# A change to a kernel

A Trainium2 kernel in Tile. Each change is traced through the code before it is run; then its result is given, and at the end why.

## The inputs

From the reference program:

~~~python
D_MODEL = 1024
BATCH = 1
SEQ = 512
DEPTH = 2
CHUNK = 64
EPS = 1e-6
HEAD_DIM = 64
H_A = D_MODEL // (2 * HEAD_DIM)
A_PREV_CHUNKS = 8
MAX_REL_DIST = 256
H_B = D_MODEL // (2 * HEAD_DIM)
H_B_KV = H_B // 4
B_WINDOW = 128
B_PREV_CHUNKS = B_WINDOW // CHUNK
ATTN_PROJ = 3 * H_A * HEAD_DIM + H_B * HEAD_DIM + 2 * H_B_KV * HEAD_DIM
D_INNER = 2 * D_MODEL
SSM_HEAD_DIM = 64
SSM_HEADS = D_INNER // SSM_HEAD_DIM
SSM_GROUPS = 4
SSM_STATE = 128
SSM_CONV = 4
SSD_CHUNK = 64
SSM_CONV_CH = D_INNER + 2 * SSM_GROUPS * SSM_STATE
SSM_PROJ = D_INNER + SSM_CONV_CH + SSM_HEADS
D_FF = ((8 * D_MODEL // 3 + 127) // 128) * 128
FFN_CONV = 3
N_A_LAYERS = DEPTH // 2
N_B_LAYERS = DEPTH - N_A_LAYERS
CONV_WIDTH = 31
DIFF_HEADS = 8
DIFF_HEAD_DIM = 64
DIFF_V_DIM = 2 * DIFF_HEAD_DIM
ROT_DIM = DIFF_HEAD_DIM // 4
ROPE_THETA = 500000.0
Q_BLOCK = 128
MEM_TOKENS = 256
MEM_HEADS = 4
MEM_HEAD_DIM = D_MODEL // MEM_HEADS
FFN_HIDDEN = -(-(8 * D_MODEL) // (3 * 256)) * 256
def setup_inputs(seed=0):
    out = dict(first_inputs(seed))
    for name, value in second_inputs(seed + 1).items():
        if name != "x":
            out[name + "_2"] = value
    return out
def setup_inputs(seed=0):
    import zlib
    import numpy as np
    out = dict(_drawn_inputs(seed))
    spreads = {}
    factors = {'q_norm_a': 7.153,
     'k_norm_a': 7.672,
     'q_norm_b': 5.0,
     'k_norm_b': 4.255,
     'ffn_conv_b': 3.245,
     'norm_mix_2': 5.823,
     'norm_mem_2': 8.0,
     'norm_ffn_2': 4.509,
     'norm_final_2': 25.63,
     'conv_b_pw1_2': 8.0,
     'conv_b_dw_2': 4.812,
     'conv_ln_g_2': 4.957,
     'conv_ln_b_2': 8.0,
     'conv_b_pw2_2': 5.491,
     'kv_norm_2': 6.828,
     'diff_lambda_q1_2': 3.634,
     'diff_lambda_k1_2': 7.067,
     'diff_lambda_k2_2': 7.846,
     'diff_subln_g_2': 170.124,
     'sinks': 64.0}
    for name, (base, spread) in spreads.items():
        noise = np.random.default_rng([zlib.crc32(name.encode()), seed]).standard_normal(out[name].shape)
        drawn = base * np.exp(spread * noise) if base else spread * noise
        out[name] = __import__('jax').numpy.asarray(drawn.astype(out[name].dtype))
    for name, factor in factors.items():
        out[name] = (out[name] * factor).astype(out[name].dtype)
    return out
~~~

## The kernel

This version passes the check below. Parts that the changes do not touch are left out, as marked.

~~~python
import math
from contextlib import ExitStack
import numpy as np
import concourse.bass as bass
import concourse.tile as tile
from concourse import mybir
F32 = mybir.dt.float32
F32R = mybir.dt.float32r
I32 = mybir.dt.int32
AF = mybir.ActivationFunctionType
ALU = mybir.AluOpType
AX = mybir.AxisListType
PSUM = bass.MemoryType.PSUM
P = 128
T = 512
D = 1024
KD = D // P
FF = 2816
KF = FF // P
MT = 256
NEG = -1.0e30
LAMBDA_INIT = 0.8 - 0.6 * math.exp(-0.3)
_PRM = [
# ... lines 24 to 28 left out
    ("b_pw2", 8), ("lam", 256), ("subln", 1),
]
_OFF = {}
_n = 0
for _name, _c in _PRM:
    _OFF[_name] = _n
    _n += _c
NPRM = _n
_CST = [("ident", 128), ("tri", 128), ("dmask", 512), ("qsel", 64), ("invf", 1), ("sign", 1),
        ("ones", 128), ("bstrip", 8 * 256)]
_COFF = {}
_n = 0
for _name, _c in _CST:
    _COFF[_name] = _n
    _n += _c
NCST = _n
CST_KEEP = _COFF["bstrip"]
class WeightStream:
    def __init__(self, k, plan, ahead):
        self.k, self.plan, self.ahead = k, plan, ahead
        self.loaded = 0
        self.split = 0
        self.used = 0
        self.raw, self.ready = {}, {}
    def _load(self, upto):
        k = self.k
        while self.loaded < min(upto, len(self.plan)):
            key, src, kt, n, sp = self.plan[self.loaded]
            raw = k.wpool.tile([P, 1024], F32, tag="raw", name=f"raw{self.loaded}", bufs=k.RAW)
            k.nc.sync.dma_start(out=raw[:, : kt * n].rearrange("p (k n) -> p k n", n=n), in_=src)
            self.raw[self.loaded] = raw
            self.loaded += 1
    def _split(self, upto):
        k = self.k
        while self.split < min(upto, len(self.plan)):
            i = self.split
            key, src, kt, n, sp = self.plan[i]
            raw = self.raw.pop(i)
            m = kt * n
            if sp:
                hi = k.wpool.tile([P, 1024], F32R, tag="whi", name=f"whi{i}", bufs=k.SPL)
                lo = k.wpool.tile([P, 1024], F32R, tag="wlo", name=f"wlo{i}", bufs=k.SPL)
                k.nc.scalar.copy(out=hi[:, :m], in_=raw[:, :m])
                k.nc.vector.tensor_tensor(out=lo[:, :m], in0=raw[:, :m], in1=hi[:, :m].bitcast(F32), op=ALU.subtract)
                v = lambda t: t[:, :m].rearrange("p (k n) -> p k n", n=n)
                self.ready[i] = (v(hi), v(lo))
            else:
                self.ready[i] = (raw[:, :m].rearrange("p (k n) -> p k n", n=n), None)
            self.split += 1
    def get(self, key, ahead=None):
        i = self.used
        assert self.plan[i][0] == key, (self.plan[i][0], key)
        self.used += 1
        ahead = self.ahead if ahead is None else ahead
        self._load(i + 1 + ahead + 1)
        self._split(i + 1 + ahead)
        return self.ready.pop(i)
class K:
    RAW = 3
    SPL = 3
    FILL_LN = 24
    FILL_STEP = 2.8
    FILL_OFF = 35
    FILL_LEAD = 8
    LATE = 2
    SEG_ACT = ()
    POOL_CONV = (0, 3, 6)
    def __init__(self, ctx, tc, d, out, stop=None):
        self.ctx, self.tc, self.nc, self.d, self.out = ctx, tc, tc.nc, d, out
        self.stop = stop
        self.uid = 0
        tp = lambda **kw: ctx.enter_context(tc.tile_pool(**kw))
        self.cpool = tp(name="const", bufs=1)
        self.wpool = tp(name="weights", bufs=1)
        self.xpool = tp(name="resid", bufs=1)
        self.hpool = tp(name="h", bufs=1)
        self.tpool = tp(name="temps", bufs=2)
        self.ps = tp(name="psum", bufs=2, space=PSUM)
        self.acc_tags = ["acc", "tp", "o"]
        self.acc_i = 0
    def name(self, s):
        self.uid += 1
        return f"{s}_{self.uid}"
    def tmp(self, tag, shape=(P, T), dt=F32, bufs=None, pool=None):
        return (pool or self.tpool).tile(list(shape), dt, tag=tag, name=self.name(tag), bufs=bufs or 2)
    def bank(self, tag):
        return self.ps.tile([P, T], F32, tag=tag, name=self.name(tag), bufs=2)
    def acc(self):
        t = self.acc_tags[self.acc_i % len(self.acc_tags)]
        self.acc_i += 1
        return self.bank(t)
    def prm(self, name, i=0, n=1, rows=P):
        o = _OFF[name] + i
        return self.prm_t[:rows, o : o + n]
    def mm(self, out, lhsT, rhs, start, stop):
        self.nc.tensor.matmul(out=out, lhsT=lhsT, rhs=rhs, start=start, stop=stop)
    def tt(self, out, a, b, op, eng=None):
        (eng or self.nc.vector).tensor_tensor(out=out, in0=a, in1=b, op=op)
    def stt(self, out, a, s, b, op0, op1, eng=None):
        (eng or self.nc.vector).scalar_tensor_tensor(out=out, in0=a, scalar=s, in1=b, op0=op0, op1=op1)
    def ts(self, out, a, s1, op0, s2=None, op1=None, eng=None):
        e = eng or self.nc.vector
        if s2 is None:
            e.tensor_scalar(out=out, in0=a, scalar1=s1, scalar2=None, op0=op0)
        else:
            e.tensor_scalar(out=out, in0=a, scalar1=s1, scalar2=s2, op0=op0, op1=op1)
    def act(self, out, a, func, **kw):
        self.nc.scalar.activation(out=out, in_=a, func=func, **kw)
    def split(self, hi, lo, src):
        self.nc.scalar.copy(out=hi, in_=src)
        self.tt(lo, src, hi.bitcast(F32), ALU.subtract)
    def transpose(self, out, in_):
        n = in_.shape[0]
        self.nc.tensor.transpose(out, in_, self.ident[:n, :n])
    def rsqrt(self, out, v, shape, tag, pool=None):
        nc = self.nc
        s = self.tmp("rs_i" + tag, shape, I32, 1, pool)
        t = self.tmp("rs_t" + tag, shape, F32, 1, pool)
        self.ts(s, v.bitcast(I32), 1, ALU.logical_shift_right)
        self.ts(s, s, -1, ALU.mult, 1597463007, ALU.add)
        y = s.bitcast(F32)
        for it in range(3):
            self.stt(t, y, -0.5, y, ALU.mult, ALU.mult)
            self.tt(t, t, v, ALU.mult)
            self.stt(out, t, 1.5, y, ALU.add, ALU.mult)
            y = out
    def block(self, keys, hi, lo, kts, out, first=True, last=True, n=None):
        kk = 0
        tot = len(kts)
        for key in keys:
            whi, wlo = self.ws.get(key)
            for c in range(whi.shape[1]):
                k = kts[kk]
                self.mm(out, whi[:, c, :], hi[k], first and kk == 0, False)
                self.mm(out, whi[:, c, :], lo[k], False, False)
                self.mm(out, wlo[:, c, :], hi[k], False, last and kk == tot - 1)
                kk += 1
        assert kk == tot
    def proj(self, name, j, hi, lo, pt=None):
        pt = self.acc() if pt is None else pt
        self.block([(name, j)], hi, lo, list(range(len(hi))), pt)
        return pt
    def proj2(self, a, b, hi, lo, tags=None, late=1):
        pts = [self.acc() if tags is None else self.bank(tags[i]) for i in range(2)]
        ws = [self.ws.get(a), self.ws.get(b, self.ws.ahead - 1)]
        n = len(hi)
        for ks in (range(n - late), range(n - late, n)):
            for pt, (whi, wlo) in zip(pts, ws):
                for k in ks:
                    self.mm(pt, whi[:, k, :], hi[k], k == 0, False)
                    self.mm(pt, whi[:, k, :], lo[k], False, False)
                    self.mm(pt, wlo[:, k, :], hi[k], False, k == n - 1)
        return pts
    def proj_tok(self, name, half, hi, lo, evac):
        pts = [self.bank(t) for t in ("acc", "acc", "tp", "tp")]
        for c in range(4):
            whi, wlo = self.ws.get((name, half * 4 + c))
            for kc in range(2):
                k = 2 * c + kc
                for t in range(4):
                    sl = slice(t * P, (t + 1) * P)
                    self.mm(pts[t], hi[k][:, sl], whi[:, kc, :], k == 0, False)
                    self.mm(pts[t], hi[k][:, sl], wlo[:, kc, :], False, False)
                    self.mm(pts[t], lo[k][:, sl], whi[:, kc, :], False, k == KD - 1)
        for t in range(4):
            evac(t, pts[t])
    def stats(self, sq):
        pst = self.bank("sc")
        for j in range(4):
            self.mm(pst[:, j : j + 1], sq[:, j * P : (j + 1) * P], self.ones[:, 0:1], True, True)
        return pst
    def rows(self, col, tag="rbc", bufs=2, pool=None):
        pb = self.bank("sc")
        for j in range(4):
            self.mm(pb[:, j * P : (j + 1) * P], col[:, j : j + 1].to_broadcast([P, P]), self.ident, True, True)
        r = self.tmp(tag, bufs=bufs, pool=pool)
        self.nc.scalar.copy(out=r, in_=pb)
        return r
    def rstd_col(self, sq, n, eps):
        pst = self.stats(sq)
        v = self.tmp("v4", (P, 4))
        self.ts(v, pst[:, :4], 1.0 / n, ALU.mult, eps, ALU.add)
        r = self.tmp("r4", (P, 4))
        self.rsqrt(r, v, (P, 4), "4")
        return r
    def new_h(self):
        self.hhi = [self.hpool.tile([P, T], F32R, tag=f"hhi{k}", name=self.name(f"hhi{k}"), bufs=1) for k in range(KD)]
        self.hlo = [self.hpool.tile([P, T], F32R, tag=f"hlo{k}", name=self.name(f"hlo{k}"), bufs=1) for k in range(KD)]
    def h_tile(self, k, gain):
        g = self.prm(*gain)
        self.act(self.hhi[k], self.x[k], AF.Copy, scale=g)
        self.stt(self.hlo[k], self.x[k], g, self.hhi[k].bitcast(F32), ALU.mult, ALU.subtract)
    def sq_tile(self, k):
        if k == 0:
            self.sq = self.tmp("sqsum", bufs=1)
            self.act(self.sq, self.x[k], AF.Square)
        else:
            s = self.tmp("sqt")
            self.act(s, self.x[k], AF.Square)
            self.tt(self.sq, self.sq, s, ALU.add)
    def x_done(self, k, gain):
        if gain is not None:
            if k == 0:
                self.new_h()
            self.h_tile(k, (gain[0], gain[1] * KD + k))
        self.sq_tile(k)
    def norm_done(self, eps=1e-6):
        self.rcol = self.rstd_col(self.sq, D, eps)
        self.rbc = self.rows(self.rcol)
    def add_resid(self, k, pt, gain):
        self.tt(self.x[k], self.x[k], pt, ALU.add)
        self.x_done(k, gain)
        if gain is None:
            self.act(self.x[k], self.x[k], AF.Copy, scale=self.prm("norm_final_2", k))
    def evac(self, out, pt):
        self.tt(out, pt, self.rbc[: pt.shape[0]], ALU.mult)
    def setup(self):
        nc, d = self.nc, self.d
        self.x = [self.xpool.tile([P, T], F32, tag=f"x{k}", name=f"x{k}", bufs=1) for k in range(KD)]
        self.prm_t = self.cpool.tile([P, NPRM], F32, name="prm")
        self.cst = self.cpool.tile([P, CST_KEEP], F32, name="cst")
# ... lines 250 to 256 left out
        self.identr = self.cpool.tile([P, 32], F32R, name="identr")
# ... lines 258 to 270 left out
    def softmax_unit(self, key, n):
        pass
    def attention(self):
        nc, d, tc = self.nc, self.d, self.tc
        ctx = ExitStack()
        with ctx:
            pool = ctx.enter_context(tc.tile_pool(name="attn", bufs=1, reuse_waits="tile"))
# ... lines 278 to 280 left out
            pss = self.ps.tile([32, T], F32, tag="sc", name="qkstat", bufs=2)
            tiles = [("kb", 0)] + [("qb", j) for j in range(4)] + [("ka", j) for j in range(4)] + [("qa", j) for j in range(4)]
            pend = []
            def stat(i, sq):
                self.mm(pss, self.qsel[:, 32 - 2 * i : 64 - 2 * i], sq, i == 0, i == 12)
# ... lines 286 to 304 left out
            for i, nm in enumerate(("q_norm_a", "q_norm_b")):
                self.ts(gq[:, i : i + 1], self.prm(nm), 0.125, ALU.mult)
            nsink = mk("nsink", (P, 8))
            self.ts(nsink, self.prm("sinks", 0, 8), -1.0, ALU.mult)
            strips = []
            for h in range(8):
                s = mk("strip", bufs=4)
                strips.append(s)
                def fill(h=h, s=s):
                    nc.sync.dma_start(out=s, in_=d["relpos"][h])
                    nc.vector.memset(s[0:64, 448:512], NEG)
                strips[h] = (s, fill)
            rq = mk("rq", (32, T))
            v = mk("rqv", (32, T))
            self.ts(v, pss, 1.0, ALU.mult, 1e-6, ALU.add)
            self.rsqrt(rq, v, (32, T), "q", pool)
            rqh, rql = mk("rqh", (32, T), F32R), mk("rql", (32, T), F32R)
            self.split(rqh, rql, rq)
            for i, (nm, j) in enumerate(tiles):
                g = {"kb": self.prm("k_norm_b"), "ka": self.prm("k_norm_a"),
                     "qb": gq[:, 1:2], "qa": gq[:, 0:1]}[nm]
                pb = self.bank("sc")
                self.mm(pb, qbc[:, i * P : (i + 1) * P], rqh, True, False)
                self.mm(pb, qbc[:, i * P : (i + 1) * P], rql, False, True)
                self.stt(qk[i], qk[i], g, pb, ALU.mult, ALU.mult)
            va = mk("va", (P, 4, T))
            self.proj_tok("attn_va", 0, hi, lo,
                          lambda t, p: self.act(va[:, t, :], p, AF.Copy, scale=self.rcol[:, t : t + 1]))
            vb = mk("vb", (P, 4, P))
            pt = self.bank("o")
            for t in range(4):
                self.transpose(pt[:, t * P : (t + 1) * P], vbT[:, t * P : (t + 1) * P])
            nc.scalar.copy(out=vb.rearrange("p a b -> p (a b)"), in_=pt)
            kb, qb, ka, qa = qk[0], qk[1:5], qk[5:9], qk[9:13]
            units = [(kind, j, qt) for kind in "ab" for j in range(4) for qt in range(4)]
            self.ohi, self.olo = [None] * 8, [None] * 8
            st = {}
            def info(u):
                kind, j, qt = u
                if kind == "a":
                    return 0, (qt + 1) * P
                return max(qt - 1, 0) * P, (1 if qt == 0 else 2) * P
            def s1(u):
# ... lines 348 to 355 left out
                for s in range(2):
                    pb = slice(64 * s, 64 * s + 64)
                    self.mm(psc[s][:, :n], q[pb, qt * P : (qt + 1) * P], kk[pb, k0 : k0 + n], True, True)
                for s in range(2):
                    if kind == "a" and qt == 0:
                        strips[2 * j + s][1]()
                    sc = self.tmp("att_s", bufs=2, pool=pool)
                    if kind == "a":
                        bias = strips[2 * j + s][0][:, T - n : T]
                        init = 3.0e38
                    else:
                        bias = bst[:, j + 4 * s, 256 - n : 256]
                        init = nsink[:, j + 4 * s : j + 4 * s + 1]
                    nc.vector.tensor_tensor_reduce(out=sc[:, :n], in0=psc[s][:, :n], in1=bias, scale=-1.0, scalar=init,
                                                   op0=ALU.add, op1=ALU.min, accum_out=nm[:, s : s + 1])
                    m = n
                    if kind == "b":
                        nc.gpsimd.tensor_copy(out=sc[:, n : n + 1], in_=init)
                        m = n + 1
                    self.act(p[:, s, :m], sc[:, :m], AF.Exp, scale=-1.0, bias=nm[:, s : s + 1], accum_out=z[:, s : s + 1])
                st[u] = [p, z]
            def s2(u):
                p, z = st[u]
                _, n = info(u)
                r = self.tmp("att_r2", (P, 2), bufs=4)
                nc.vector.reciprocal(out=r, in_=z)
                for s in range(2):
                    self.ts(p[:, s, :n], p[:, s, :n], r[:, s : s + 1], ALU.mult)
            def s3(u):
                p = st[u][0]
                _, n = info(u)
                pT = self.tmp("att_pT", (P, 2, T), bufs=2, pool=pool)
                for s in range(2):
# ... lines 389 to 391 left out
                    if s == 0 or u[0] == "a":
                        nc.scalar.copy(out=pT[:, s, :n], in_=pt[:, :n])
                    else:
                        nc.vector.tensor_copy(out=pT[:, s, :n], in_=pt[:, :n])
# ... lines 396 to 417 left out
    def pipeline(self, units, stages):
        lag = max(l for _, l in stages)
        for i in range(len(units) + lag):
            for f, l in stages:
                if 0 <= i - l < len(units):
                    f(units[i - l])
    def norm_out(self, name, hi, lo, gain, late=1):
        first = self.proj2((name, 0), (name, 1), hi, lo, late=late)
        for j in range(KD):
            pt = first[j] if j < 2 else self.proj(name, j, hi, lo)
            self.add_resid(j, pt, gain)
        self.norm_done()
    def ffn(self, tag, layer, gain, conv):
        nc, tc = self.nc, self.tc
        with tc.tile_pool(name="ffn" + tag, bufs=1, reuse_waits="tile") as pool:
# ... lines 433 to 436 left out
            for j in range(KF):
# ... lines 438 to 441 left out
                if conv:
# ... lines 443 to 446 left out
                    c = mk("fc", bufs=2)
                    self.act(c, g[:, 2:], AF.Identity, scale=w(2), bias=self.prm("ffn_conv_b", layer * KF + j))
                    self.stt(c, g[:, 1 : T + 1], w(1), c, ALU.mult, ALU.add)
                    self.stt(c, g[:, 0:T], w(0), c, ALU.mult, ALU.add)
                else:
                    c = mk("fc", bufs=2)
# ... lines 453 to 464 left out
            self.norm_done()
    def merge(self, a, b):
        n, m, j = len(a), len(b), 0
        for i, f in enumerate(a):
            f()
            while j < m and (j + 1) * n <= (i + 1) * m:
                b[j]()
                j += 1
        while j < m:
            b[j]()
            j += 1
    def ssm_dt(self, mk):
        nc = self.nc
        R = (32, T)
        pt = self.acc()
        whi, wlo = self.ws.get(("ssm_dt", 0))
        for k in range(KD):
            self.mm(pt[:32], whi[:, k, :], self.hhi[k], k == 0, False)
            self.mm(pt[:32], whi[:, k, :], self.hlo[k], False, False)
            self.mm(pt[:32], wlo[:, k, :], self.hhi[k], False, k == KD - 1)
        v, e, q, s, r = (mk(n, R) for n in ("y0", "y1", "y2", "y3", "gsq"))
        self.evac(v, pt[:32])
        self.ts(v, v, self.prm("ssm_dt_bias", rows=32), ALU.add)
        self.stt(e, v, -1.0, v, ALU.mult, ALU.min)
        self.act(e, e, AF.Exp)
        self.ts(q, e, 2.0, ALU.add)
        nc.vector.reciprocal(out=r, in_=q)
        self.tt(q, e, r, ALU.mult)
        self.tt(r, q, q, ALU.mult)
        self.ts(s, r, 1.0 / 13, ALU.mult)
        for c in (11, 9, 7, 5, 3):
            self.stt(s, s, 1.0 / c, r, ALU.add, ALU.mult)
        self.stt(s, s, 1.0, q, ALU.add, ALU.mult)
        self.ts(v, v, 0.0, ALU.max)
        dt = e
        self.stt(dt, s, 2.0, v, ALU.mult, ALU.add)
        na = mk("na", (32, 1))
        self.act(na, self.prm("ssm_a_log", rows=32), AF.Exp)
        self.ts(v, dt, na, ALU.mult, -1.0, ALU.mult)
        acs = mk("dt_acs", R)
        for c in range(4):
            sl = slice(c * P, (c + 1) * P)
            nc.vector.tensor_tensor_scan(out=acs[:, sl], data0=self.ones[:32, :], data1=v[:, sl], initial=0.0,
                                         op0=ALU.mult, op1=ALU.add)
        w = q
        for c in range(4):
            sl = slice(c * P, (c + 1) * P)
            self.ts(w[:, sl], acs[:, sl], acs[:, (c + 1) * P - 1 : (c + 1) * P], ALU.subtract)
        self.act(w, w, AF.Exp, scale=-1.0)
        self.tt(w, w, dt, ALU.mult)
        el = mk("dt_el", (32, 4))
        self.act(el, acs.rearrange("p (c l) -> p c l", l=P)[:, :, P - 1], AF.Exp)
        eld = mk("dt_eld", (32, 4, 32))
        self.tt(eld, self.ident[:32, :32].unsqueeze(1).to_broadcast([32, 4, 32]),
                el.unsqueeze(2).to_broadcast([32, 4, 32]), ALU.mult)
        self.acs_hi, self.acs_lo = mk("acs_hi", R, F32R), mk("acs_lo", R, F32R)
        self.split(self.acs_hi, self.acs_lo, acs)
        def tail():
            pt = self.bank("tp")
            for i, t in enumerate((acs, dt, w)):
                for c in range(4):
                    o = (i * 4 + c) * 32
                    self.transpose(pt[:, o : o + 32], t[:, c * P : (c + 1) * P])
            self.mm(pt[:, 384:512], self.ones[:32, :], eld.rearrange("p a b -> p (a b)"), True, True)
            tok = mk("dt_tok", (P, 4, 4, 32))
            flat = tok.rearrange("p a b c -> p (a b c)")
            self.act(flat[:, :P], pt[:, :P], AF.Copy, scale=-1.0)
            nc.scalar.copy(out=flat[:, P:], in_=pt[:, P:])
            self.nacs_tok, self.dt_tok, self.w_tok, self.el_bc = (tok[:, i] for i in range(4))
        return tail
    def ssm(self):
        nc, d, tc = self.nc, self.d, self.tc
        with tc.tile_pool(name="ssm", bufs=1, reuse_waits="tile") as pool:
            mk = lambda tag, shape=(P, T), dt=F32, bufs=1: self.tmp(tag, shape, dt, bufs, pool)
            hi, lo = self.hhi, self.hlo
            xs, bt, ct = {}, {}, {}
            def conv_tile(i, store, key, tag, pt=None):
                def f(pt=pt):
                    pt = self.proj("ssm_xbc", i, hi, lo) if pt is None else pt
                    g = mk("cpad", (P, T + 3), bufs=2)
                    nc.vector.memset(g[:, 0:3], 0.0)
                    self.evac(g[:, 3:], pt)
                    w = lambda t: self.prm("ssm_conv_w", t * 24 + i)
                    c = mk(tag, bufs=2)
                    self.act(c, g[:, 3:], AF.Identity, scale=w(3), bias=self.prm("ssm_conv_b", i))
                    for t in (2, 1, 0):
                        self.stt(c, g[:, t : t + T], w(t), c, ALU.mult, ALU.add)
                    self.act(c, c, AF.Silu)
                    store[key] = c
                return f
            def group_proj(g):
                return ([conv_tile(16 + g, bt, g, "bt"), conv_tile(20 + g, ct, g, "ct")]
                        + [conv_tile(4 * g + j, xs, (g, j), f"xs{j}") for j in range(4)])
            zs, yt, yn = {}, {}, {}
            def z_tile(g, j):
                def f():
                    pt = self.proj("ssm_z", 4 * g + j, hi, lo)
                    z = mk(f"z{j}")
                    self.evac(z, pt)
                    self.act(z, z, AF.Silu)
                    zs[(g, j)] = z
                return f
            def out_chunk(g, c):
                def f():
                    whi, wlo = self.ws.get(("ssm_out", 4 * g + c))
                    yh, yl = yn[g]
                    for b in range(2):
                        pt = self.acc()
                        for k in range(4):
                            self.mm(pt, whi[:, 4 * b + k, :], yh[k], k == 0, False)
                            self.mm(pt, whi[:, 4 * b + k, :], yl[k], False, False)
                            self.mm(pt, wlo[:, 4 * b + k, :], yh[k], False, k == 3)
                        n = 2 * c + b
                        if g < 3:
                            self.tt(self.x[n], self.x[n], pt, ALU.add)
                        else:
                            self.add_resid(n, pt, ("norm_ffn", 1))
                return f
            def ssd(g):
                st = {}
                B, C = bt[g], ct[g]
                u = []
                def u0():
                    pt = self.bank("tp")
                    for c in range(4):
                        self.transpose(pt[:, c * P : (c + 1) * P], B[:, c * P : (c + 1) * P])
                    btok = mk("btok")
                    nc.scalar.copy(out=btok, in_=pt)
                    pc = self.bank("tp")
                    for c in range(4):
                        sl = slice(c * P, (c + 1) * P)
                        self.mm(pc[:, sl], B[:, sl], C[:, sl], True, True)
                    cb = mk("cbm")
                    self.tt(cb.rearrange("p (c l) -> p c l", l=P), pc.rearrange("p (c l) -> p c l", l=P),
                            self.tri.unsqueeze(1).to_broadcast([P, 4, P]), ALU.mult)
                    st["btok"], st["cb"] = btok, cb
                def chunk(c):
                    def f():
                        pt = self.bank("tp")
                        for j in range(4):
                            self.transpose(pt[:, j * P : (j + 1) * P], xs[(g, j)][:, c * P : (c + 1) * P])
                        v3 = lambda t: t.rearrange("p (h e) -> p h e", e=64)
                        bc = lambda t: t[:, c, 8 * g : 8 * g + 8].unsqueeze(2).to_broadcast([P, 8, 64])
                        xd = mk(f"xd{c}")
                        self.tt(v3(xd), v3(pt), bc(self.dt_tok), ALU.mult)
                        st["xd", c] = xd
                        if c < 3:
                            xw = mk("xw", bufs=2)
                            self.tt(v3(xw), v3(pt), bc(self.w_tok), ALU.mult)
                            st["xw", c] = xw
                    return f
                def state(c):
                    def f():
                        pt = self.bank("tp")
                        self.mm(pt, st["btok"][:, c * P : (c + 1) * P], st["xw", c], True, True)
                        s = mk(f"s{c}")
                        if c == 0:
                            nc.scalar.copy(out=s, in_=pt)
                        else:
                            v3 = lambda t: t.rearrange("p (h e) -> p h e", e=64)
                            self.tt(v3(s), v3(st["s", c - 1]),
                                    self.el_bc[:, c, 8 * g : 8 * g + 8].unsqueeze(2).to_broadcast([P, 8, 64]), ALU.mult)
                            self.tt(s, s, pt, ALU.add)
                        st["s", c] = s
                    return f
                u.append(u0)
                for c in range(4):
                    u.append(chunk(c))
                    if 1 <= c < 4:
                        u.append(state(c - 1))
                def head_a(e):
                    def f():
                        h = 8 * g + e
                        pb = self.bank("sc")
                        sel = self.identr[:32, h : h + 1].to_broadcast([32, P])
                        self.mm(pb, sel, self.acs_hi, True, False)
                        self.mm(pb, sel, self.acs_lo, False, True)
                        m = mk("seg", bufs=3)
                        ce = mk("ce", (P, 384), bufs=3)
                        self.act(ce, pb[:, P:], AF.Exp)
                        for c in range(4):
                            sl = slice(c * P, (c + 1) * P)
                            if e % 4 in self.SEG_ACT:
                                self.act(m[:, sl], pb[:, sl], AF.Exp, bias=self.nacs_tok[:, c, h : h + 1])
                            else:
                                self.ts(m[:, sl], pb[:, sl], self.nacs_tok[:, c, h : h + 1], ALU.add, 0.0, ALU.min)
                        if e % 4 in self.SEG_ACT:
                            self.stt(m, m, 1.0, st["cb"], ALU.min, ALU.mult)
                        else:
                            self.act(m, m, AF.Exp)
                            self.tt(m, m, st["cb"], ALU.mult)
                        self.tt(ce, ce, C[:, P:], ALU.mult, eng=nc.gpsimd)
                        st["m", e], st["ce", e] = m, ce
                    return f
                def pair_b(j):
                    def f():
                        py = self.bank("o")
                        hs = [(e, slice(64 * (e % 2), 64 * (e % 2) + 64), slice(64 * e, 64 * e + 64)) for e in (2 * j, 2 * j + 1)]
                        for c in range(4):
                            sl = slice(c * P, (c + 1) * P)
                            for e, rows, ec in hs:
                                self.mm(py[rows, sl], st["xd", c][:, ec], st["m", e][:, sl], True, c == 0)
                            if c > 0:
                                for e, rows, ec in hs:
                                    self.mm(py[rows, sl], st["s", c - 1][:, ec], st["ce", e][:, (c - 1) * P : c * P], False, True)
                        y = mk(f"y{j}")
                        self.stt(y, xs[(g, j)], self.prm("ssm_d", 4 * g + j), py, ALU.mult, ALU.add)
                        self.tt(y, y, zs[(g, j)], ALU.mult)
                        yt[(g, j)] = y
                        if j == 0:
                            st["sq"] = mk("gsq")
                            self.act(st["sq"], y, AF.Square)
                        else:
                            s = self.tmp("sqt")
                            self.act(s, y, AF.Square)
                            self.tt(st["sq"], st["sq"], s, ALU.add)
                    return f
                u.append(head_a(0))
                u.append(head_a(1))
                for j in range(4):
                    if j < 3:
                        u.append(head_a(2 * j + 2))
                    u.append(pair_b(j))
                    if j < 3:
                        u.append(head_a(2 * j + 3))
                def norm():
                    rb = self.rows(self.rstd_col(st["sq"], 512, 1e-6), tag="rbg", bufs=1, pool=pool)
                    yh = [mk(f"yh{j}", dt=F32R) for j in range(4)]
                    yl = [mk(f"yl{j}", dt=F32R) for j in range(4)]
                    for j in range(4):
                        y = yt[(g, j)]
                        self.stt(y, y, self.prm("ssm_norm", 4 * g + j), rb, ALU.mult, ALU.mult)
                        self.split(yh[j], yl[j], y)
                    yn[g] = (yh, yl)
                u.append(norm)
                return u
            pb, pc = self.proj2(("ssm_xbc", 16), ("ssm_xbc", 20), hi, lo)
            tail = self.ssm_dt(mk)
            first = group_proj(0)
            first[0](pb)
            first[1](pc)
            for f in first[2:]:
                f()
            tail()
            for g in range(4):
                fill = [z_tile(g, j) for j in range(4)]
                if g < 3:
                    fill += group_proj(g + 1)
                if g > 0:
                    fill += [out_chunk(g - 1, c) for c in range(4)]
                late = fill[-self.LATE :] if g == 3 else []
                fill[0]()
                self.merge(ssd(g), fill[1 : len(fill) - len(late)])
                for f in late:
                    f()
            for c in range(4):
                out_chunk(3, c)()
            self.norm_done()
    def mem_kv(self, layer, pool, spill=False):
# ... lines 724 to 727 left out
        else:
            dram = self.ctx.enter_context(self.tc.tile_pool(name="dram", bufs=1, space=bass.MemoryType.DRAM))
            self.kv_dram = [dram.tile([P, KD, MT], F32, name="k1"), dram.tile([P, 2, D], F32, name="v1")]
# ... lines 731 to 736 left out
        def put(dst, dram, pt):
            if spill:
                dst = self.tmp("kvout", pt.shape, F32, 2, pool)
            i = nc.scalar.copy(out=dst, in_=pt)
            if spill:
                nc.scalar.dma_start(out=dram, in_=dst)
            return i
        def kblock(j):
            def f():
                w, _ = self.ws.get((f"mem_k{layer}", j))
                pt = self.acc()
                for k in range(KD):
                    self.mm(pt[:, :MT], w[:, k, :], mT[:, k, :], k == 0, k == KD - 1)
                return put(None if spill else kT[:, j, :], self.kv_dram[0][:, j, :] if spill else None, pt[:, :MT])
            return f
        def vhalf(h):
            st = {}
            def part(c):
                def f():
# ... lines 756 to 762 left out
                    if c == 3:
                        for t in range(2):
                            sl = slice(h * T, (h + 1) * T)
                            i = put(None if spill else v[:, t, sl], self.kv_dram[1][:, t, sl] if spill else None, st["p"][t])
                        return i
                return f
            return [part(c) for c in range(4)]
        return kT, v, [kblock(j) for j in range(KD)] + vhalf(0) + vhalf(1)
    def conformer(self, fill):
        nc, tc = self.nc, self.tc
        with tc.tile_pool(name="conf", bufs=1, reuse_waits="tile") as pool:
# ... lines 774 to 776 left out
            for j in range(KD):
# ... lines 778 to 782 left out
                self.evac(sg, pg)
                self.act(sg, sg, AF.Sigmoid, bias=self.prm("b_pw1", KD + j))
                if pa is None:
                    pa = self.proj("pw1_a", j, hi, lo)
# ... lines 787 to 789 left out
                nc.vector.memset(u[:, 0:30], 0.0)
                self.stt(u[:, 30:], a, self.prm("b_pw1", j), sg, ALU.add, ALU.mult)
                us.append(u)
            for j in range(KD):
                c = mk(f"cv{j}")
                self.act(c, us[j][:, 30:], AF.Identity, scale=self.prm("w_dw", 30 * KD + j), bias=self.prm("b_dw", j))
                cv.append(c)
            def tap(j, t):
                w = self.prm("w_dw", t * KD + j)
                if j in self.POOL_CONV:
                    m = mk("tap", bufs=8)
                    self.act(m, us[j][:, t : t + T], AF.Copy, scale=w)
                    self.tt(cv[j], cv[j], m, ALU.add, eng=nc.gpsimd)
                else:
                    self.stt(cv[j], us[j][:, t : t + T], w, cv[j], ALU.mult, ALU.add)
            rest = [j for j in range(KD) if j not in self.POOL_CONV]
            for js in [rest[i : i + 2] for i in range(0, len(rest), 2)]:
# ... lines 807 to 830 left out
            mu = self.tmp("mu4", (P, 4))
            self.ts(mu, pst[:, :4], 1.0 / D, ALU.mult)
            mub = self.rows(mu, tag="mub", bufs=1, pool=pool)
            for j in range(KD):
                self.tt(cv[j], cv[j], mub, ALU.subtract)
                if j == 0:
                    self.act(s1, cv[j], AF.Square)
# ... lines 838 to 843 left out
            for j in range(KD):
                self.tt(cv[j], cv[j], rb, ALU.mult)
                self.act(cv[j], cv[j], AF.Silu, scale=self.prm("ln_g", j), bias=self.prm("ln_b", j))
                self.split(self.hhi[j], self.hlo[j], cv[j])
            yhi, ylo = self.hhi, self.hlo
            for f in fill[self.FILL_LN :]:
                f()
            for j in range(KD):
                pt = self.proj("pw2", j, yhi, ylo)
                self.stt(self.x[j], pt, self.prm("b_pw2", j), self.x[j], ALU.add, ALU.add)
                self.sq_tile(j)
            self.new_h()
# ... lines 856 to 858 left out
    def mem(self, layer, kT, v):
        nc, tc = self.nc, self.tc
        with tc.tile_pool(name=f"mem{layer}", bufs=1, reuse_waits="tile") as pool:
# ... lines 862 to 870 left out
            qs = mk("qs", (P, 4))
            self.ts(qs, self.rcol, 0.0625, ALU.mult)
            def halves(tag, src):
                t = [mk(tag + w, src.shape, F32R, 2) for w in ("hi", "lo")]
                self.split(*t, src)
                return t
            ohi = [mk(f"ohi{k}", dt=F32R) for k in range(8)]
            olo = [mk(f"olo{k}", dt=F32R) for k in range(8)]
            def s1(u):
# ... lines 880 to 894 left out
                for a in range(2):
                    sl = slice((2 * i + a) * P, (2 * i + a + 1) * P)
                    o = psc[:, a * MT : (a + 1) * MT]
                    for kk in range(2):
                        qhi, qlo = q[2 * h + kk]
                        self.mm(o, qhi[:, sl], khi[:, kk, :], kk == 0, False)
                        self.mm(o, qhi[:, sl], klo[:, kk, :], False, False)
                        self.mm(o, qlo[:, sl], khi[:, kk, :], False, kk == 1)
                nm = self.tmp("att_m2", (P, 2), bufs=4)
                nc.vector.tensor_reduce(out=nm, in_=psc.rearrange("p (a n) -> p a n", a=2), axis=AX.X, op=ALU.max, negate=True)
# ... lines 905 to 907 left out
                for a in range(2):
                    sl = slice(a * MT, (a + 1) * MT)
                    self.act(p[:, sl], psc[:, sl], AF.Exp, scale=qs[:, 2 * i + a : 2 * i + a + 1], bias=nm[:, a : a + 1],
                             accum_out=z[:, a : a + 1])
                st[u] = [p, z]
            def s2(u):
                if u[0] == "q":
                    return
                p, z = st[u]
                r = self.tmp("att_r2", (P, 2), bufs=4)
                nc.vector.reciprocal(out=r, in_=z)
                for a in range(2):
                    sl = slice(a * MT, (a + 1) * MT)
                    self.ts(p[:, sl], p[:, sl], r[:, a : a + 1], ALU.mult)
            def s3(u):
                if u[0] == "q":
                    return
                p = st[u][0]
                pt = self.bank("tp")
                for kt in range(2):
                    for a in range(2):
                        o = kt * MT + a * P
                        self.transpose(pt[:, o : o + P], p[:, a * MT + kt * P : a * MT + (kt + 1) * P])
                pT = mk("pThi", dt=F32R, bufs=2), mk("pTlo", dt=F32R, bufs=2)
                self.split(*pT, pt)
                st[u] = pT
# ... lines 934 to 953 left out
    def rope(self, mk):
# ... lines 955 to 958 left out
        nc.vector.tensor_copy(out=n, in_=pi)
        self.ts(a, n, self.invf, ALU.mult)
        big = 12582912.0
        two_pi = 2.0 * math.pi
        c1 = 6.28125
        c2 = round((two_pi - c1) * 2.0**21) / 2.0**21
        c3 = two_pi - c1 - c2
        self.ts(n, a, 1.0 / two_pi, ALU.mult, big, ALU.add)
        self.ts(n, n, big, ALU.subtract)
        self.stt(r, n, -c1, a, ALU.mult, ALU.add)
        self.stt(r, n, -c2, r, ALU.mult, ALU.add)
        self.stt(r, n, -c3, r, ALU.mult, ALU.add)
        lim = 3.1415925
        cos, sin = mk("rp_cos"), mk("rp_sin")
        self.ts(a, r, lim, ALU.min, -lim, ALU.max)
        self.act(sin, a, AF.Sin)
        self.ts(sin, sin, self.sign, ALU.mult)
        self.ts(r, r, math.pi / 2, ALU.add)
        self.ts(n, r, math.pi, ALU.is_gt, two_pi, ALU.mult)
        self.tt(r, r, n, ALU.subtract)
        self.ts(r, r, lim, ALU.min, -lim, ALU.max)
        self.act(cos, r, AF.Sin)
        return cos, sin
    def diff(self, load):
        nc, tc = self.nc, self.tc
        with tc.tile_pool(name="diff", bufs=1, reuse_waits="tile") as pool:
# ... lines 985 to 988 left out
            sinq = mk("sinq")
            self.ts(sinq, sin, 0.125, ALU.mult)
            mask = list(range(8, 16)) + list(range(8)) + list(range(16, 32))
            def turn(out, pt, f, eng=None):
                raw, sw = mk("rp_n"), mk("rp_r")
                nc.scalar.copy(out=raw, in_=pt)
                nc.vector.stream_shuffle(sw, raw, mask)
                self.stt(out, pt, f, cos, ALU.mult, ALU.mult)
                if eng is None:
                    self.stt(sw, sw, f, sin, ALU.mult, ALU.mult)
                else:
                    self.tt(sw, sw, sinq, ALU.mult, eng=eng)
                self.tt(out, out, sw, ALU.add, eng=eng)
            lm = mk("lam", (P, 8))
            pr = mk("lamp", (P, 64))
            for i in range(2):
                nc.vector.tensor_tensor_reduce(out=pr, in0=self.prm("lam", 128 * i, 64), in1=self.prm("lam", 128 * i + 64, 64),
                                               scale=1.0, scalar=0.0, op0=ALU.mult, op1=ALU.add, accum_out=lm[:, i : i + 1])
            self.act(lm[:, 2:4], lm[:, 0:2], AF.Exp)
            self.tt(lm[:, 4:5], lm[:, 3:4], lm[:, 2:3], ALU.subtract)
            self.ts(lm[:, 5:6], lm[:, 4:5], LAMBDA_INIT, ALU.subtract)
            nlam = lm[:, 5:6]
            self.ts(lm[:, 6:7], self.prm("subln"), 1.0 - LAMBDA_INIT, ALU.mult)
            gsub = lm[:, 6:7]
            hi, lo = self.hhi, self.hlo
# ... lines 1014 to 1018 left out
            for h in range(2):
                self.proj_tok("diff_v", h, hi, lo,
                              lambda t, p: self.act(v[:, t, h * T : (h + 1) * T], p, AF.Copy, scale=self.rcol[:, t : t + 1]))
            self.new_h()
            for k in range(KD):
# ... lines 1024 to 1034 left out
            def s1(u):
# ... lines 1036 to 1045 left out
                for c in range(2):
                    pb = slice(64 * c, 64 * c + 64)
                    psc = self.bank("sc")
                    self.mm(psc[:, :n], q[j][pb, qt * P : (qt + 1) * P], kT[j][pb, :n], True, True)
                    sc = mk("sc", bufs=2)
                    nm = self.tmp("att_m", (P, 1), bufs=4)
                    nc.vector.tensor_tensor_reduce(out=sc[:, :n], in0=psc[:, :n], in1=self.dmask[:, T - n :], scale=-1.0,
                                                   scalar=3.0e38, op0=ALU.add, op1=ALU.min, accum_out=nm)
                    p = mk("p", bufs=4)
                    self.act(p[:, :n], sc[:, :n], AF.Exp, scale=-1.0, bias=nm, accum_out=z[:, c : c + 1])
                    st[u].append(p)
                st[u].append(z)
            def s2(u):
                if u[0] == "q":
                    return
                n = (u[2] + 1) * P
                p0, p1, z = st[u]
                r = self.tmp("att_r2", (P, 2), bufs=4)
                nc.vector.reciprocal(out=r, in_=z)
                self.tt(r[:, 1:2], r[:, 1:2], nlam, ALU.mult)
                self.act(p0[:, :n], p0[:, :n], AF.Copy, scale=r[:, 0:1])
                self.stt(p0[:, :n], p1[:, :n], r[:, 1:2], p0[:, :n], ALU.mult, ALU.add)
            def s3(u):
                if u[0] == "q":
                    return
                n = (u[2] + 1) * P
                p = st[u][0]
                pt = self.bank("tp")
                for c in range(0, n, P):
                    self.transpose(pt[:, c : c + P], p[:, c : c + P])
                pT = mk("pT", bufs=2)
                nc.scalar.copy(out=pT[:, :n], in_=pt[:, :n])
                st[u] = pT
            def s4(u):
                kind, j, qt = u
                if kind == "q":
                    return
                pT = st.pop(u)
                if qt == 0:
                    ob[j] = self.bank("o")
                    ss[j] = mk("oss", (P, 4), bufs=2)
                o = ob[j][:, qt * P : (qt + 1) * P]
                for kt in range(qt + 1):
                    self.mm(o, pT[:, kt * P : (kt + 1) * P], v[:, kt, j * P : (j + 1) * P], kt == 0, kt == qt)
                self.act(mk("osq", (P, P), bufs=2), o, AF.Square, accum_out=ss[j][:, qt : qt + 1])
            def s5(u):
                if u[0] == "s" and u[2] == 3:
                    self.ts(ss[u[1]], ss[u[1]], 1.0 / P, ALU.mult, 1e-5, ALU.add)
                    rc[u[1]] = mk("orc", (P, 4), bufs=2)
                    self.rsqrt(rc[u[1]], ss[u[1]], (P, 4), "4")
            def s6(u):
                if u[0] == "s" and u[2] == 3:
# ... lines 1098 to 1105 left out
                    olo.append(mk(f"olo{j}", dt=F32R))
                    self.act(ohi[j], pt, AF.Copy, scale=gsub)
                    self.stt(olo[j], pt, gsub, ohi[j].bitcast(F32), ALU.mult, ALU.subtract)
            self.pipeline(units, [(s1, 0), (s2, 1), (s3, 2), (s4, 3), (s5, 4), (s6, 5)])
            load()
            self.norm_out("diff_o", ohi, olo, ("norm_mem_2", 1))
    def final(self):
        for k in range(KD):
            eng = self.nc.gpsimd if k in (1, 4, 6) else self.nc.vector
            self.tt(self.x[k], self.x[k], self.rbc, ALU.mult, eng=eng)
            (self.nc.sync if k % 2 else self.nc.scalar).dma_start(out=self.out[k], in_=self.x[k])
    def dump(self):
        for k in range(KD):
            self.nc.sync.dma_start(out=self.out[k], in_=self.x[k])
    def weights_plan(self):
        d, plan = self.d, []
        def blk(name, arr, js, keys=None, split=True):
            a = d[arr]
            for i, j in enumerate(js):
                plan.append(((name, i if keys is None else keys[i]), a[j], a.shape[2], a.shape[3], split))
# ... lines 1126 to 1128 left out
        def ffn(tag, g, u, dn):
            for j in range(KF):
                blk(tag + "_gate", g, [j], [j])
                blk(tag + "_up", u, [j], [j])
            for j in range(KD):
                for c, (k0, k1) in enumerate(((0, 8), (8, 16), (16, 22))):
                    a = d[dn]
                    plan.append(((tag + "_down", 3 * j + c), a[j][:, k0:k1, :], k1 - k0, P, True))
# ... lines 1137 to 1152 left out
        def memkv(l):
            blk(f"mem_k{l}", f"mem_k{l}", range(8), split=False)
            blk(f"mem_v{l}", f"mem_v{l}", range(8), split=False)
# ... lines 1156 to 1169 left out
    def run(self):
# ... lines 1171 to 1184 left out
        with self.tc.tile_pool(name="kv0", bufs=1, reuse_waits="tile") as kv:
# ... lines 1186 to 1196 left out
        with self.tc.tile_pool(name="kv1", bufs=1, reuse_waits="tile") as kv:
            kT = self.tmp("memK", (P, KD, MT), F32, 1, kv)
            v = self.tmp("memV", (P, 2, D), F32, 1, kv)
            def load():
                self.nc.sync.dma_start(out=kT, in_=self.kv_dram[0])
                self.nc.sync.dma_start(out=v, in_=self.kv_dram[1])
# ... lines 1203 to 1212 left out
def body(tc, d, out, stop=None):
    with ExitStack() as ctx:
        K(ctx, tc, d, out, stop).run()
def _col(v):
    v = np.asarray(v)
    return np.ascontiguousarray(v.reshape(-1, P).T)
def _blk(w, n=P):
    w = np.asarray(w)
    k, m = w.shape
    return np.ascontiguousarray(w.reshape(k // P, P, m // n, n).transpose(2, 1, 0, 3))
def _mov(w):
    w = np.asarray(w)
    k, m = w.shape
    return np.ascontiguousarray(w.reshape(k // 256, 2, P, m // 512, 512).transpose(3, 0, 2, 1, 4)).reshape(-1, P, 2, 512)
# ... lines 1227 to 1229 left out
    def put(name, a):
        c[:, _COFF[name] : _COFF[name] + a.shape[1]] = a
# ... lines 1232 to 1254 left out
def arrange(i):
# ... lines 1256 to 1258 left out
    parts = {
# ... lines 1260 to 1263 left out
        "sinks": np.tile(g["sinks"][0][None, :], (P, 1)),
# ... lines 1265 to 1271 left out
        "lam": np.tile(np.concatenate([g[f"diff_lambda_{n}_2"][0] for n in ("q1", "k1", "q2", "k2")])[None, :], (P, 1)),
        "subln": _col(g["diff_subln_g_2"][0]),
    }
    for nm in ("q_norm_a", "k_norm_a", "q_norm_b", "k_norm_b"):
        parts[nm] = np.tile(g[nm][0], 2)[:, None]
# ... lines 1277 to 1308 left out
def kernel(**inputs):
# ... lines 1310 to 1314 left out
    args = {
        n: nc.dram_tensor(n, a.shape, mybir.dt.from_np(a.dtype), kind="ExternalInput").ap() for n, a in arrays.items()
    }
    out = nc.dram_tensor("out", (KD, P, T), F32, kind="ExternalOutput").ap()
# ... lines 1319 to 1323 left out
~~~

## The check

Each version is built for the chip and then run in the instruction-level simulator with its race detector on. The run must end, and the outputs must be finite and agree with the reference within bounds. A version can fail by a data race, a semaphore race, a deadlock, NaN or inf, wrong values, a read of memory that it has not written, or a refusal by the build. The simulator fills memory that was never written with NaN and refuses most reads of bytes that still belong to an earlier tile. Tile gives a tile its slot at its first write; tiles of one tag take their slots in the order in which the code first writes them, while other ready work may be reordered; a deadlock over slots is found when the kernel is built.

## Change 1, to the kernel above

~~~diff
--- before.py
+++ after.py
@@ -91,7 +91,7 @@
     FILL_OFF = 35
     FILL_LEAD = 8
     LATE = 2
-    SEG_ACT = ()
+    SEG_ACT = (0, 1, 3)
     POOL_CONV = (0, 3, 6)
     def __init__(self, ctx, tc, d, out, stop=None):
         self.ctx, self.tc, self.nc, self.d, self.out = ctx, tc, tc.nc, d, out
~~~

### Trace

1. The diff has one hunk: class constant `SEG_ACT` goes from `()` to `(0, 1, 3)`. It is read only in `head_a`, in two tests of `e % 4 in self.SEG_ACT`. Touched: tile `m` (tag `seg`, `[128,512]`, bufs 3), PSUM tile `pb` (tag `sc`, bufs 2), `self.nacs_tok`, `st["cb"]`. No new tag, shape or DMA.

2. Which heads change. `head_a(e)` runs for e = 0..7 in each of four groups. e = 0,1,3,4,5,7 take the new branch and e = 2,6 keep the old one. At g=0, e=0, h=0: four `self.act(m[:, sl], pb[:, sl], AF.Exp, bias=self.nacs_tok[:, c, h : h + 1])` for columns 0-127 up to 384-511, then `self.stt(m, m, 1.0, st["cb"], ALU.min, ALU.mult)`. A middle trip, g=2, e=3, has h=19; the last, g=3, e=7, has h=31, inside the 32 columns of the tile.

3. Are the operands legal? The activation reads fp32 PSUM, takes a `[128,1]` fp32 SBUF bias and writes SBUF; the Trainium skill's ScalarE page gives per-partition pointer bias and PSUM input as ordinary. The combined vector operation has two SBUF tensor inputs, both starting at partition 0, so the different-quadrant hang does not arise. Output `m` exactly overlays `in0`, as the previous `tt(m, m, cb)` did. Legal.

4. Is the bias written before it is read, under that name? `tail()` executes before the `for g in range(4)` loop. It writes `flat[:, :P]` with scale -1.0 from the transposed `acs`; 128 columns are 4 chunks of 32 heads, hence `tok[:, 0]`, bound to `self.nacs_tok`. Index `[:, c, h:h+1]` is a real written column. `cb` is written by `u0`, the first unit of the list, before any `head_a`. Closed.

5. Do slots still turn over? For e=0, `ce` is first written by the first Exp and then `m` by the next operation, the same order as before. `m` is read by `pair_b(0)` together with e=1; e=2 takes the third slot; e=3 needs the slot of e=0, and `u` places `pair_b(0)` ahead of `head_a(3)`. Three slots suffice. For `pb`, the readers become five ScalarE operations instead of one plus four VectorE ones; its release depends on readers already issued, so no cycle forms.

6. Can PSUM readers collide? For changed heads only ScalarE reads `pb`, after both matmuls into its bank. For e=2 and 6 the ScalarE read of `ce` and the VectorE reads share a bank as before, serialised by Tile's bank tracking. The change reduces mixed access.

7. Is the arithmetic equal? Old: exp(min(x,0))·cb with x = acs[l] − acs[s]. New: min(exp(x),1)·cb. Since exp is monotone and exp(0)=1, the two agree up to table error near 0, where the minimum cuts at 1. All 512 columns of `m` are written before the `stt`. No value difference of weight.

8. Can exp overflow? `v = dt * na * -1` is negative, so `acs` falls along the 128 positions, and x is positive where l < s. At l=0, s=127, x is the sum of 127 decays. If the average decay passes about 0.70, x exceeds 88.7 and exp gives inf in fp32. The draws of `ssm_a_log` and `ssm_dt_bias` are not printed, so inf in `m` is possible and cannot be sized.

9. Does such an inf spread? `ALU.min` with 1.0 is the first operation, so inf becomes 1.0 before the multiply. `cb` is `pc * tri`; at l < s it is the masked, zero product, as the old branch also needed because it placed exp(0)=1 there. The product is 1·0 = 0, never inf·0. Where l ≥ s, x is at most about 0, so nothing overflows. Only a check of intermediate writes could object to the inf inside `m`, or a check of what the `stt` reads.

10. Does any other consumer see the raw `m`? `pair_b` uses `st["m", e]`, stored after the `stt`; Tile tracks the write-after-write and the read. The `ce` product on GpSimd is unchanged and reads SBUF only.

11. Weighing: synchronisation, slots, legality and final values all close. The riskiest new access is the unclamped Exp into `m`, closed for the outputs by `self.stt(m, m, 1.0, st["cb"], ALU.min, ALU.mult)`. The remaining risk is a transient inf being reported. The forecast is a pass, with E the alternative.

Verdict before the run: it passes the check (chance of passing: 66 in 100).

### Result

The version produced NaN or inf.

~~~text
NonfiniteError: dt.float32@sc_822_5637_set:[[512, 128], [1, 128]]_acted has 1733 nonfinite elements, 10.577392578125%
~~~

## Trying a fix

Step 8 found it, and step 9's closing reservation applies. The message's `sc` block is [128,128], 16384 elements; 1733 are nonfinite, 10.577392578125%. The later `ALU.min` cannot help the raw Exp output. A repair must clamp before Exp, still on ScalarE.

~~~diff
--- before.py
+++ after.py
@@ -529,7 +529,6 @@
             tok = mk("dt_tok", (P, 4, 4, 32))
             flat = tok.rearrange("p a b c -> p (a b c)")
-            self.act(flat[:, :P], pt[:, :P], AF.Copy, scale=-1.0)
-            nc.scalar.copy(out=flat[:, P:], in_=pt[:, P:])
-            self.nacs_tok, self.dt_tok, self.w_tok, self.el_bc = (tok[:, i] for i in range(4))
+            nc.scalar.copy(out=flat, in_=pt)
+            self.acs_tok, self.dt_tok, self.w_tok, self.el_bc = (tok[:, i] for i in range(4))
         return tail
     def ssm(self):
@@ -646,12 +645,12 @@
                             sl = slice(c * P, (c + 1) * P)
                             if e % 4 in self.SEG_ACT:
-                                self.act(m[:, sl], pb[:, sl], AF.Exp, bias=self.nacs_tok[:, c, h : h + 1])
+                                self.act(m[:, sl], pb[:, sl], AF.Relu, scale=-1.0, bias=self.acs_tok[:, c, h : h + 1])
                             else:
-                                self.ts(m[:, sl], pb[:, sl], self.nacs_tok[:, c, h : h + 1], ALU.add, 0.0, ALU.min)
+                                self.ts(m[:, sl], pb[:, sl], self.acs_tok[:, c, h : h + 1], ALU.subtract, 0.0, ALU.min)
                         if e % 4 in self.SEG_ACT:
-                            self.stt(m, m, 1.0, st["cb"], ALU.min, ALU.mult)
+                            self.act(m, m, AF.Exp, scale=-1.0)
                         else:
                             self.act(m, m, AF.Exp)
-                            self.tt(m, m, st["cb"], ALU.mult)
+                        self.tt(m, m, st["cb"], ALU.mult)
                         self.tt(ce, ce, C[:, P:], ALU.mult, eng=nc.gpsimd)
                         st["m", e], st["ce", e] = m, ce
~~~

With x = `pb` minus `acs_tok`, Relu of -x is finite and nonnegative, and Exp with scale -1.0 gives exp(min(x,0)), at most 1. Unchanged heads subtract the now positive column, so their values stay the same. Tiles, tags and first-write order stay the same. The new risks are the sign of the bias, which works out, and Relu on ScalarE with a pointer bias from PSUM, an ordinary form. A pass is likely. Chance of passing: 93 in 100.

The patched version passed the check.

The run confirms that bounding the argument before Exp removes the nonfinite result; it was not run on a chip. This cures the fault for the check. "still on ScalarE" is a choice that keeps the aim of the change, not a need: a VectorE clamp also bounds it. The six changed heads of a group gain a 512-column ScalarE pass. The `tail` and unchanged-head edits were not tested alone. The try's "now positive column" is only the column without its minus sign: `acs` sums negative terms, so the values of `acs_tok` are negative, and subtracting them gives the same x.

## Why change 1 failed

The message reports the activation's own result, so that result has to be finite, not just the value that is finally used. Before the change, `ALU.add, 0.0, ALU.min` held every argument of `self.act(m, m, AF.Exp)` at or below 0, masked positions included.

A chip likely takes no harm: the minimum with 1.0 turns inf into 1, and the mask then zeroes it.

On a chip. Only the checker objects to this; by the code and the pages no harm to the result on a chip follows (not run).

The trace in hindsight. Step 8 reached the cause and its arithmetic holds. Step 9 then closed it with "`ALU.min` with 1.0 is the first operation, so inf becomes 1.0 before the multiply". That protects the product, not the Exp's own result, and the printed check lists "NaN or inf" among the failures, apart from its rule that the outputs be finite. Step 9 named that very objection, "Only a check of intermediate writes could object", and step 11 still forecast a pass.

Step 7 called the two forms equal; they match after the minimum, but not at the intermediate write. The patched version also gives the Exp the old form's clamped argument, min(x,0), by way of Relu and the scale of -1.0. The size of the decays is not printed, so certainty was out of reach, but 127 summed decays against a limit near 88.7 called for more weight on a nonfinite result.

To carry over. When a clamp is moved from before an Exp to after it, bound the unclamped argument over all elements, the masked ones included, against about 88.7. A later minimum or mask does not keep the Exp's own fp32 result finite.
